# A change to a kernel

A Trainium2 kernel in raw Bass. Each change is traced through the code before it is run; then its result is given, and at the end why.

## The inputs

From the reference program:

~~~python
D_MODEL = 2048
BATCH = 1
SEQ = 128
DEPTH = 2
DEC_BATCH = 1
DEC_SEQ = 256
PAST_LEN = 128
GRID_W = 64
HEAD_DIM = 64
ATTN_W = D_MODEL // 2
N_HEADS = ATTN_W // HEAD_DIM
N_KV_HEADS = 4
GQA_GROUP = N_HEADS // N_KV_HEADS
KV_W = N_KV_HEADS * HEAD_DIM
POOL_W = D_MODEL // 4
POOL_WINDOWS = (2, 4, 8, 16)
POOL_GROUPS = len(POOL_WINDOWS)
POOL_GW = POOL_W // POOL_GROUPS
CONV_W = D_MODEL // 4
CONV_K = 31
MIX_W = ATTN_W + POOL_W + CONV_W
IN_W = ATTN_W + 2 * KV_W + POOL_W + 2 * CONV_W
WINDOW = 128
BLOCK = 128
D_FF = 4 * D_MODEL
ROPE_BASE = 10000.0
EPS = 1e-6
NEG = -1e30
kernel_name = 'hybrid_pool_swa_conformer_flow_step'
_drawn_inputs = setup_inputs
def setup_inputs(seed: int = 0) -> dict:
    key = jax.random.key(seed)
    ks = jax.random.split(key, 24)
    def nrm(k, shape, scale):
        return jax.random.normal(k, shape, jnp.float32) * scale
    return {
        'x_prompt': nrm(ks[0], (BATCH, SEQ, D_MODEL), 1.0),
        'x_sample': nrm(ks[1], (DEC_BATCH, DEC_SEQ, D_MODEL), 1.0),
        'cache_k': nrm(ks[2], (DEC_BATCH, DEPTH, PAST_LEN, N_KV_HEADS, HEAD_DIM), 1.0),
        'cache_v': nrm(ks[3], (DEC_BATCH, DEPTH, PAST_LEN, N_KV_HEADS, HEAD_DIM), 1.0),
        'c': nrm(ks[4], (DEC_BATCH, D_MODEL), 1.0),
        'c_ctx': nrm(ks[5], (D_MODEL,), 1.0),
        'w_ada': nrm(ks[6], (DEPTH, D_MODEL, 6 * D_MODEL), D_MODEL ** -0.5),
        'b_ada': nrm(ks[7], (DEPTH, 6 * D_MODEL), 0.02),
        'g_pre1': 1.0 + nrm(ks[8], (DEPTH, D_MODEL), 0.02),
        'g_post1': 1.0 + nrm(ks[9], (DEPTH, D_MODEL), 0.02),
        'g_pre2': 1.0 + nrm(ks[10], (DEPTH, D_MODEL), 0.02),
        'g_post2': 1.0 + nrm(ks[11], (DEPTH, D_MODEL), 0.02),
        'w_in': nrm(ks[12], (DEPTH, D_MODEL, IN_W), D_MODEL ** -0.5),
        'sink': nrm(ks[13], (DEPTH, N_HEADS), 0.5),
        'w_pool': nrm(ks[14], (DEPTH, POOL_GROUPS, POOL_GW, POOL_GW), POOL_GW ** -0.5),
        'pool_scale': 1.0 + nrm(ks[15], (DEPTH, POOL_W), 0.1),
        'conv_dw': nrm(ks[16], (DEPTH, CONV_K, CONV_W), CONV_K ** -0.5),
        'conv_b': nrm(ks[17], (DEPTH, CONV_W), 0.02),
        'conv_ln_g': 1.0 + nrm(ks[18], (DEPTH, CONV_W), 0.02),
        'conv_ln_b': nrm(ks[19], (DEPTH, CONV_W), 0.02),
        'w_conv_pw': nrm(ks[20], (DEPTH, CONV_W, CONV_W), CONV_W ** -0.5),
        'w_out': nrm(ks[21], (DEPTH, MIX_W, D_MODEL), MIX_W ** -0.5),
        'w_mlp1': nrm(ks[22], (DEPTH, D_MODEL, D_FF), D_MODEL ** -0.5),
        'w_mlp2': nrm(ks[23], (DEPTH, D_FF, D_MODEL), D_FF ** -0.5),
    }
def setup_inputs(seed=0):
    import zlib
    import numpy as np
    out = dict(_drawn_inputs(seed))
    spreads = {}
    factors = {'g_pre1': 2.946,
     'g_post1': 4.326,
     'g_pre2': 4.622,
     'g_post2': 4.843,
     'sink': 64.0,
     'conv_b': 7.116,
     'conv_ln_g': 8.0,
     'conv_ln_b': 8.0,
     'cache_k': 8.0,
     'cache_v': 8.0}
    for name, (base, spread) in spreads.items():
        noise = np.random.default_rng([zlib.crc32(name.encode()), seed]).standard_normal(out[name].shape)
        drawn = base * np.exp(spread * noise) if base else spread * noise
        out[name] = __import__('jax').numpy.asarray(drawn.astype(out[name].dtype))
    for name, factor in factors.items():
        out[name] = (out[name] * factor).astype(out[name].dtype)
    return out
~~~

## The kernel

This version passes the check below. Parts that the changes do not touch are left out, as marked.

~~~python
from contextlib import ExitStack
import concourse.bass as bass
from concourse import mybir
F32 = mybir.dt.float32
F32R = mybir.dt.float32r
ALU = mybir.AluOpType
ACT = mybir.ActivationFunctionType
AX_X = mybir.AxisListType.X
P = 128
D = 2048
DEPTH = 2
CTX, LAT = 128, 256
TOK = CTX + LAT
GROUPS = ((0, 0, CTX), (1, CTX, TOK))
DT = D // P
# ... lines 16 to 18 left out
TAPS = 31
CONV_UNITS = 26
# ... lines 21 to 26 left out
CHUNK = 8
CHUNKS = D_FF // P // CHUNK
NC = 512
TT = TOK // P
Q_IN, Q_OUT, Q_MLP = 0, 12, 20
Q_CHUNK = 8
Q_LAYER = Q_MLP + CHUNKS * Q_CHUNK
B_IN, B_MLP = 0, 12
# ... lines 35 to 49 left out
WIDE_BLOCKS = ({0: ((0, 20, 1), (1, 0, 2), (1, 1, 2)), 4: ((1, 8, 3), (1, 9, 3), (1, 10, 3))},
               {0: ((1, 20, 1),), 4: ()})
def half_of_quad(layer, lo, blocks=3):
    return {k: 2 * s + h for s in range(min(blocks, len(WIDE_BLOCKS[layer][lo]))) for h, k in enumerate(WIDE_QUADS[s])}
def blocks_of_chunk(layer, lo, blocks=3):
    return min(blocks, len(WIDE_BLOCKS[layer][lo]))
def turn_quad(layer, lo, blocks=3):
    n = blocks_of_chunk(layer, lo, blocks)
    return WIDE_TURNS[n - 1] if n else None
def turns_before(layer, lo, i):
    return i + (TURNS + layer * (LATE_TURNS + 1) + lo)
def wide_before(layer, lo, i, slot):
    return i * len(WIDE_BLOCKS[layer][lo]) + (ADA_WIDE * layer + 3 * lo * (1 - layer) + slot)
# ... lines 63 to 69 left out
BANK_ACC, BANK_ADA = 4, 7
# ... lines 71 to 78 left out
LAT_BANKS = ((0, 1), (2, 7), (4, 5), (6, 3))
# ... lines 80 to 84 left out
STEPS = [(pair, what) for pair in range(HEADS // 2) for what in range(3)]
LAST = len(STEPS)
AHEAD = 4
ADA_STEPS = 3 * (ADA_BLOCKS - ADA_MIX) // 2
ROW_CHUNKS = (256, 384, 512, 896)
def taps_at(u):
    done = [min(4 * TAPS, -(-4 * TAPS * max(v, 0) // CONV_UNITS)) for v in (u, u + 1)]
# ... lines 92 to 98 left out
        self.engine, self.sem, self.n = engine, sem, 0
# ... lines 100 to 107 left out
def backbone(nc, x_prompt, x_sample, cache_k, cache_v, c, c_ctx, w_ada, b_ada, g_pre1, g_post1, g_pre2,
# ... lines 109 to 111 left out
    with ctx:
# ... lines 113 to 130 left out
        h_hi = new("h_hi", [DT, TOK], F32R)
        h_lo = new("h_lo", [DT, TOK], F32R)
# ... lines 133 to 137 left out
        full = new("full", [DT, TOK])
        hid_hi = at("hid_hi", [CHUNK, TOK], F32R, t_at)
        hid_lo = at("hid_lo", [CHUNK, TOK], F32R, t_at + 4 * CHUNK * TOK)
# ... lines 141 to 179 left out
        rot = at("rot", [4, LAT], F32, t_off(prob_n))
        ck = at("ck", [256], F32, t_off(prob_n + 4 * LAT))
        k_out = at("k_out", [256], F32, t_off(prob_n + 4 * LAT + 256))
        cos_t = at("cos_t", [LAT], F32, t_off(2 * prob_n))
        sin_t = at("sin_t", [LAT], F32, t_off(2 * prob_n + LAT))
# ... lines 185 to 188 left out
        rot2 = at("rot2", [4, LAT], F32, t_off(o_pw))
# ... lines 190 to 220 left out
        ps = ctx.enter_context(nc.psum_tensor("ps", [P, 8, 512], F32))
        gate_rows = nc.dram_tensor("gate_rows", [2 * DEPTH, 2, D], F32).ap()
        def sems(names):
            return [sem(n) for n in names.split()]
        raw_landed = [sem(f"raw_landed{s}") for s in range(SLOTS)]
        ada_landed = [sem(f"ada_landed{s}") for s in range(SLOTS)]
        aside_landed = [sem(f"aside_landed{s}") for s in range(SLOTS)]
        hi_ready, lo_ready, unit_used, acc_free = sems("hi_ready lo_ready unit_used acc_free")
        acc_done, acc_added, side_done, side_free = sems("acc_done acc_added side_done side_free")
        f_done, f_added, f_squared, gates_turned, gates_copied, rows_stored, gates_landed, gate_done, coefs_ready = sems(
            "f_done f_added f_squared gates_turned gates_copied rows_stored gates_landed gate_done coefs_ready")
# ... lines 232 to 237 stand in the diff
        rows_landed, sinks_landed, consts_ready = sems("rows_landed sinks_landed consts_ready")
        prompt_landed, sample_landed = sems("prompt_landed sample_landed")
        rows_turned, cond_raw, cond_sig, cond_ready, x_turned, x_copied = sems(
            "rows_turned cond_raw cond_sig cond_ready x_turned x_copied")
        x_updated, full_ready, h_hi_ready, h_ready = sems("x_updated full_ready h_hi_ready h_ready")
        conv_w_landed, pads_ready, sig_ready, conv_ready, ln_sum, cen_ready, csq_ready, csq_used = sems(
            "conv_w_landed pads_ready sig_ready conv_ready ln_sum cen_ready csq_ready csq_used")
        glu_ready, edge_landed = sems("glu_ready edge_landed")
        masks_ready = sem("masks_ready")
        lnv_ready, lnstd_ready, ln_ready, silu_sig, conv_act, pw_ready, pw_hi, pw_done = sems(
            "lnv_ready lnstd_ready ln_ready silu_sig conv_act pw_ready pw_hi pw_done")
        pool_summed, pooled, pool_mm, pool_hi, pool_done = sems("pool_summed pooled pool_mm pool_hi pool_done")
        rope_landed, cachev_landed, kv_turned, v_ready, ck_turned, ck_taken, kd_ready, kv_out = sems(
            "rope_landed cachev_landed kv_turned v_ready ck_turned ck_taken kd_ready kv_out")
        s_ready, nb_ready, s_read, p_ready, rden_ready, pn_ready, t_ready, pt_ready, o_ready, o_taken, o_hi, o_done = sems(
            "s_ready nb_ready s_read p_ready rden_ready pn_ready t_ready pt_ready o_ready o_taken o_hi o_done")
        relu_ready, sqh_ready, hidh_ready, hid_ready, facc_zero = sems("relu_ready sqh_ready hidh_ready hid_ready facc_zero")
        y_stored, c_landed, c_turned = sems("y_stored c_landed c_turned")
        dve_chain, pool_chain = sems("dve_chain pool_chain")
        def quad(layer, phase):
            return layer * Q_LAYER + phase
        def blk(layer, phase):
            return layer * B_LAYER + phase
        def per_token(t, n, lo=0, hi=TOK):
            return t[:, lo:hi].unsqueeze(1).to_broadcast([P, n, hi - lo])
        def wide(w, j):
            return w[:, j % 4, :, :].rearrange("p a b -> p (a b)").rearrange("p (k n) -> p k n", k=2)
        def tokens(t):
            return slice(P * t, P * t + P)
        def ctx_turned(p, g):
            return 8 * (p - 1) + g + 1
# ... lines 269 to 277 stand in the diff
            def load_unit(j, q, src, skew=0):
                sp.wait_ge(lo_ready, 4 * q + (j - 3 + skew))
                sp.dma_start(raw[:, j % 4, :, :], src).then_inc(raw_landed[j % 4], 16)
            def load_wide(j, q, w, layer, row, col, wait=True):
                if wait:
# ... lines 283 to 290 left out
            def load_ada_late(b, j):
                sp.wait_ge(ada_used, wide_before(0, 4, 3, 2) * 8 + (4 * (ADA_BLOCKS + b) + j - 3))
                src = w_ada[1, 1024 * b + 2 * P * j:1024 * b + 2 * P * j + 2 * P, LATE_BLOCK * NC:LATE_BLOCK * NC + NC]
                sp.dma_start(wide(ada_raw, j), src.rearrange("(k p) n -> p k n", p=P)).then_inc(ada_landed[j], 16)
            def load_ada_wide(layer, lo, i, b, j):
                sp.wait_ge(ada_used, wide_before(layer, lo, i, 0) * 8 + (4 * (ADA_BLOCKS + b) + j - 3))
                of, begin, step = WIDE_BLOCKS[layer][lo][b // 2]
                src = w_ada[of, 1024 * (b % 2) + 2 * P * j:1024 * (b % 2) + 2 * P * j + 2 * P, bass.ds(i * (step * NC) + begin * NC, NC)]
# ... lines 299 to 301 left out
            def load_blocks(layer, w, q, col, ada, first_ada=False):
                for j in range(8):
                    load_unit(j, q, part(w, layer, 512 * (j % 4), col + UC * (j // 4)))
                    if ada is not None and j >= 4:
                        load_ada(0, ada, 0, j % 4)
                    elif ada is not None and not first_ada:
                        load_ada(0, ada - 2, 1, j)
# ... lines 309 to 399 left out
        def _(pool):
# ... lines 401 to 410 left out
            def ctx_lows(p):
                for g in range(4):
                    kts = slice(4 * g, 4 * g + 4)
# ... lines 414 to 417 left out
                    nc.gpsimd.tensor_tensor(h_lo[:, kts, tokens(0)], full[:, kts, tokens(0)], h_hi[:, kts, tokens(0)].bitcast(F32),
                                            ALU.subtract).then_inc(ctx_lo, 1)
            for layer in range(DEPTH):
                if layer == 0:
                    pool.wait_ge(h_ready, 8)
                else:
                    ctx_lows(2 * layer)
                    pool.wait_ge(ctx_lo, 4 * 2 * layer)
                    pool.wait_ge(norm_lo, 4 * 2 * layer)
# ... lines 427 to 443 left out
                pool.wait_ge(acc_free, blk(layer, 6))
# ... lines 445 to 470 left out
                done = layer * LAST
                def normalise(s):
                    n, k = (TOK if STEPS[s][1] else CTX), s % 2
                    pool.wait_ge(rden_ready, done + s + 1)
                    nc.gpsimd.tensor_tensor(prob[:, k, :, 0:n], prob[:, k, :, 0:n], rden[:, k, :].unsqueeze(2).to_broadcast([P, 2, n]),
                                            ALU.mult).then_inc(pn_ready, 1)
                def out_low(s):
                    pair, what = STEPS[s]
                    pool.wait_ge(o_hi, done + s + 1)
                    nc.gpsimd.tensor_tensor(h_lo[:, pair, tokens(what)], o_sb[:, s % 2, :], h_hi[:, pair, tokens(what)].bitcast(F32),
                                            ALU.subtract).then_inc(o_done, 1)
# ... lines 482 to 487 left out
                pool.wait_ge(ctx_lo, 4 * (2 * layer + 1))
                pool.wait_ge(norm_lo, 4 * (2 * layer + 1))
# ... lines 490 to 492 left out
        def _(act):
            def w_high(j, q, to=None):
                act.wait_ge(raw_landed[j % 4], 16 * (q + (j // 4 + 1)))
                dst = w_hi if to is None else to
                nc.scalar.activation(dst[:, j % 4, :, :], raw[:, j % 4, :, :], ACT.Copy).then_inc(hi_ready, 1)
# ... lines 498 to 526 left out
            def copy_out(pair, tile):
                nc.scalar.activation(z[:, bass.ds(tile, 2), :], ps[:, 2 * pair:2 * pair + 2, 0:TOK], ACT.Copy).then_inc(acc_free, 1)
            def two_out(tile):
                return {3: lambda: copy_out(0, tile), 7: lambda: copy_out(1, tile + 2)}
            def h_high(i):
                act.wait_ge(full_ready, i + 1)
                nc.scalar.activation(h_hi[:, 2 * i:2 * i + 2, :], full[:, 2 * i:2 * i + 2, :], ACT.Copy).then_inc(h_hi_ready, 1)
# ... lines 534 to 552 left out
            def modulate(kt, a, b, src, layer, k, shift):
                return nc.scalar.activation(full[:, kt, a:b], src, ACT.Identity, scale=coef[:, k, kt, a // P > 0:(a // P > 0) + 1],
                                            bias=mods[:, layer, shift + kt, a // P > 0:(a // P > 0) + 1])
            def modulate_ctx(p, g, *how):
                act.wait_ge(xt_ready, ctx_turned(p, g))
                for i in range(4):
                    last = modulate(4 * g + i, 0, CTX, ps[:, CTX_BANKS[g], P * i:P * i + P], *how)
                last.then_inc(full_act, 1)
            def modulate_lat(p, g, *how):
                act.wait_ge(xt_ready, lat_turned(p, g))
# ... lines 563 to 568 stand in the diff
            def high_lat(p, g):
                act.wait_ge(full_act, lat_full(p, g))
                act.wait_ge(full_dve, lat_full(p, g))
                nc.scalar.activation(h_hi[:, 4 * g:4 * g + 4, CTX:TOK], full[:, 4 * g:4 * g + 4, CTX:TOK], ACT.Copy).then_inc(norm_hi, 1)
            def close_stage(r, q, layer, k, shift):
                p, how = r + 1, (layer, k, shift)
# ... lines 575 to 581 left out
                square_x(r, 1)
                square_f(r, 3, 2)
                root_x(p, 1)
                root_f(r, 2)
                act.wait_ge(coefs_ready, 2 * r + 2)
                modulate_ctx(p, 0, *how)
# ... lines 588 to 596 stand in the diff
                act.wait_ge(unit_used, 4 * q + 4)
                w_high(3, q + 1)
                high_ctx(p, 2)
                modulate_lat(p, 2, *how)
                high_lat(p, 2)
                high_ctx(p, 3)
                modulate_lat(p, 3, *how)
                high_lat(p, 3)
# ... lines 605 to 622 left out
            for g in range(12):
                b, j = divmod(g, 4)
                act.wait_ge(x_turned, g + 1)
                nc.scalar.activation(full[:, 4 * j:4 * j + 4, P * b:P * b + P],
                                     ps[:, X_BANKS[g % 2], :].rearrange("p (t n) -> p t n", n=P), ACT.Copy).then_inc(x_copied, 1)
# ... lines 628 to 632 left out
            for layer in range(DEPTH):
# ... lines 634 to 641 left out
                else:
                    with act.Fori(0, 2) as i:
                        eight_units(quad(layer, Q_IN) + i * 2, two_out(i * 4 + CA0))
                act.wait_ge(acc_free, blk(layer, 4))
                nc.scalar.activation(z[:, CG0:CG0 + 4, :], z[:, CG0:CG0 + 4, :], ACT.Sigmoid).then_inc(sig_ready, 1)
                for k, tile in enumerate((PU0, K0, Q0)):
                    eight_units(quad(layer, Q_IN + 4) + k * 2, two_out(tile))
# ... lines 649 to 670 left out
                nc.scalar.activation(vt[:, 2, :], ps[:, 5, 0:256], ACT.Copy).then_inc(v_ready, 1)
                nc.scalar.activation(k_out[:, :], ps[:, 5, 256:512], ACT.Copy).then_inc(v_ready, 1)
                store_gates(2 * layer)
                for t in range(4):
                    act.wait_ge(pw_ready, 4 * layer + t + 1)
                    nc.scalar.activation(h_hi[:, 12 + t, :], ps[:, t, 0:TOK], ACT.Copy).then_inc(pw_hi, 1)
                done = layer * LAST
                def exps(s):
                    pair, what = STEPS[s]
                    n, k = (TOK if what else CTX), s % 2
                    act.wait_ge(nb_ready, done + s + 1)
                    if done + s >= 2:
                        act.wait_ge(t_ready, done + s - 1)
# ... lines 684 to 688 left out
                def out_high(s):
                    pair, what = STEPS[s]
                    act.wait_ge(o_taken, done + s + 1)
                    nc.scalar.activation(h_hi[:, pair, tokens(what)], o_sb[:, s % 2, :], ACT.Copy).then_inc(o_hi, 1)
                def side_copy(n, t):
                    if t < 2:
                        act.wait_ge(side_done, 8 * layer + 2 * n + t + 1)
                    else:
                        act.wait_ge(unit_used, 4 * (quad(layer, Q_OUT) + n) + 4)
# ... lines 698 to 700 left out
                    nc.scalar.activation(dst, ps[:, BANK_ACC + t, :], ACT.Copy).then_inc(side_free, 1)
# ... lines 702 to 723 left out
                def relu_out(pair, tile, ch, b):
                    hidden = ch * 4 + b
                    nc.scalar.activation(z[:, 16:18, :], ps[:, 2 * pair:2 * pair + 2, 0:TOK], ACT.Relu).then_inc(acc_free, 1)
                    act.wait_ge(acc_free, blk(layer, B_MLP + 1) + ch * B_CHUNK + b)
                    act.wait_ge(hid_ready, hidden + (32 * layer + 1))
                    nc.scalar.activation(z[:, 18:20, :], z[:, 16:18, :], ACT.Square).then_inc(sqh_ready, 1)
                    act.wait_ge(sqh_ready, hidden + (32 * layer + 1))
                    nc.scalar.activation(hid_hi[:, bass.ds(tile, 2), :], z[:, 18:20, :], ACT.Copy).then_inc(hidh_ready, 1)
# ... lines 732 to 745 left out
                act.wait_ge(hid_ready, 32 * (layer + 1) + 1)
# ... lines 747 to 754 left out
        def _(dve):
            chain = Chain(dve, dve_chain)
            nc.vector.memset(rden[:, 0, 1:2], 0.0).then_inc(hid_ready, 1)
            for i in range(TT):
                nc.vector.memset(row_sum[:, i // 2, i % 2:i % 2 + 1], 0.0).then_inc(acc_added, 1)
            def w_low(j, q, spare=False, skew=0):
                high, low = (e_hi, e_lo) if spare else (w_hi, w_lo)
                dve.wait_ge(hi_ready, 4 * q + (j + 1 + skew))
                nc.vector.tensor_tensor(low[:, j % 4, :, :], raw[:, j % 4, :, :], high[:, j % 4, :, :].bitcast(F32),
                                        ALU.subtract).then_inc(lo_ready, 1)
# ... lines 765 to 780 left out
            def products(block, b, j, mark0, turned, turns, slot):
                n, k0 = block * 2 + (ADA_BLOCKS + b), mark0 + 3 * (4 * b + j)
                begin = b % 2 == 0 and j == 0
# ... lines 784 to 815 left out
            def chunk_mods(layer, lo, i, n):
                for slot in range(n):
                    of, begin, step = WIDE_BLOCKS[layer][lo][slot]
                    block_mods(turns_before(layer, lo, i), n, slot, of, i * (4 * step) + 4 * begin)
            def eight_units(q, before=None, after=None, prefetch=8):
                for j in range(8):
# ... lines 822 to 825 left out
                    for f in (after or {}).get(j, ()):
# ... lines 827 to 865 left out
            def modulate(kt, a, b, src, layer, k, shift):
                return nc.vector.tensor_scalar(full[:, kt, a:b], src, coef[:, k, kt, a // P > 0:(a // P > 0) + 1],
                                               mods[:, layer, shift + kt, a // P > 0:(a // P > 0) + 1], ALU.mult, ALU.add)
            def modulate_ctx(p, g, *how):
                dve.wait_ge(xt_ready, ctx_turned(p, g))
                for i in range(4):
                    last = modulate(4 * g + i, 0, CTX, ps[:, CTX_BANKS[g], P * i:P * i + P], *how)
                last.then_inc(full_dve, 1)
            def modulate_lat(p, g, *how):
                dve.wait_ge(xt_ready, lat_turned(p, g))
# ... lines 876 to 881 stand in the diff
                nc.vector.tensor_tensor(h_lo[:, kts, CTX:TOK], full[:, kts, CTX:TOK], h_hi[:, kts, CTX:TOK].bitcast(F32),
                                        ALU.subtract).then_inc(norm_lo, 1)
            def last_quad(r, n):
                return quad(r // 2, Q_OUT + 4 if r % 2 == 0 else Q_MLP + (CHUNKS - 1) * Q_CHUNK + 4) + n
            def close_stage(r, before, layer, k, shift, q):
                p, how = r + 1, (layer, k, shift)
# ... lines 888 to 894 left out
                    sum_squares_x(r, t - 1)
                    sum_squares_f(r, t)
                    norm_x(p, t - 1)
                    update_x(r, t)
                dve.wait_ge(coefs_ready, 2 * r + 2)
# ... lines 900 to 908 stand in the diff
                for g in (2, 3):
                    modulate_lat(p, g, *how)
                    low_lat(p, g)
            def turned_gates(r, bank, col):
                dve.wait_ge(gates_turned, r + 1)
# ... lines 914 to 947 left out
            def rows_mods(n):
                tile = DT * (n % 2) + 4 * (n // 2)
                dve.wait_ge(ada_turned, 2 * n + 2)
                for b in range(2):
                    kts = slice(tile + 2 * b, tile + 2 * b + 2)
                    nc.vector.tensor_tensor(mods[:, 0, kts, :],
                                            ps[:, ADA_FIRST[n % 2], 4 * b:4 * b + 4].rearrange("p (t g) -> p t g", g=2),
                                            pb[:, 0, kts].unsqueeze(2).to_broadcast([P, 2, 2]), ALU.add).then_inc(mods_ready, 1)
            def first_rows(c):
                quad_kts = slice(4 * c, 4 * c + 4)
# ... lines 958 to 970 left out
                for i in (2 * c, 2 * c + 1):
                    kts = slice(2 * i, 2 * i + 2)
# ... lines 973 to 975 left out
                    nc.vector.tensor_tensor(h_lo[:, kts, :], full[:, kts, :], h_hi[:, kts, :].bitcast(F32),
                                            ALU.subtract).then_inc(h_ready, 1)
# ... lines 978 to 982 left out
            for layer in range(DEPTH):
# ... lines 984 to 1015 left out
                for i in range(3):
                    after = {j: [lambda c=c: tap(c) for c in taps_at(8 * i + j)] for j in range(8)}
# ... lines 1018 to 1027 left out
                def center():
                    dve.wait_ge(ln_sum, layer + 1)
                    chain.link(nc.vector.tensor_scalar(rstd[:, :], ps[:, BANK_SUM, 0:TOK], 1.0 / 512, None, ALU.mult))
                    nc.vector.tensor_tensor(act_in[:, :, :], conv[:, :, :], per_token(rstd, 4), ALU.subtract).then_inc(cen_ready, 1)
# ... lines 1032 to 1052 left out
                def pool_low():
                    for g in range(4):
                        dve.wait_ge(pool_hi, 4 * layer + g + 1)
                        nc.vector.scalar_tensor_tensor(out=h_lo[:, 8 + g, :], in0=ps[:, g, 0:TOK],
                                                       scalar=pa[:, layer, POOL_S + g:POOL_S + g + 1],
                                                       in1=h_hi[:, 8 + g, :].bitcast(F32), op0=ALU.mult, op1=ALU.subtract).then_inc(pool_done, 1)
# ... lines 1059 to 1081 left out
                after = {j: [lambda c=c: tap(c) for c in taps_at(24 + j)] for j in range(8)}
# ... lines 1083 to 1090 left out
                for t in range(4):
                    dve.wait_ge(pw_hi, 4 * layer + t + 1)
                    nc.vector.tensor_tensor(h_lo[:, 12 + t, :], ps[:, t, 0:TOK], h_hi[:, 12 + t, :].bitcast(F32), ALU.subtract).then_inc(pw_done, 1)
                dve.wait_ge(masks_ready, 2 * (layer + 1))
                done = layer * LAST
                def stats(s):
                    pair, what = STEPS[s]
                    k = s % 2
                    dve.wait_ge(s_ready, done + s + 1)
# ... lines 1100 to 1106 left out
                    nc.vector.tensor_tensor(sink_in[:, k, :], nbias[:, k, :], nsinks[:, layer, 2 * pair:2 * pair + 2], ALU.subtract).then_inc(nb_ready, 1)
                def denominator(s):
                    k = s % 2
                    dve.wait_ge(p_ready, done + s + 1)
                    chain.link(nc.vector.tensor_tensor(row_sum[:, k, :], row_sum[:, k, :], sink_e[:, k, :], ALU.add))
                    nc.vector.reciprocal(rden[:, k, :], row_sum[:, k, :]).then_inc(rden_ready, 1)
                def turned_out(s):
                    pair, what = STEPS[s]
                    dve.wait_ge(t_ready, done + s + 1)
# ... lines 1116 to 1120 left out
                def take_out(s):
                    dve.wait_ge(o_ready, done + s + 1)
                    if done + s >= 2:
                        dve.wait_ge(o_done, done + s - 1)
# ... lines 1125 to 1170 left out
                def hidden_low(tile, n):
                    dve.wait_ge(hidh_ready, n + 1)
                    nc.vector.tensor_tensor(hid_lo[:, bass.ds(tile, 2), :], z[:, 18:20, :], hid_hi[:, bass.ds(tile, 2), :].bitcast(F32),
                                            ALU.subtract).then_inc(hid_ready, 1)
                def ada_products(lo, i, b, j, mark0):
                    products(wide_before(layer, lo, i, 0), b, j, mark0, flipped, turns_before(layer, lo, i), b // 2)
                def add_acc(ch, n, t):
# ... lines 1178 to 1180 left out
                    if t < 2:
                        dve.wait_ge(acc_done, ch * 8 + (56 * layer + 2 * n + t + 1))
                    else:
                        dve.wait_ge(unit_used, ch * (4 * Q_CHUNK) + 4 * quad(layer, Q_MLP + 4 + n) + 4)
                    dve.wait_ge(acc_added, i + 3)
                    dst = facc[:, place(n), t, :]
                    nc.vector.tensor_tensor(dst, dst, ps[:, BANK_ACC + t, :], ALU.add).then_inc(acc_added, 1)
                last_layer = layer == DEPTH - 1
                def mlp_quad(lo, i, k, mark0, adds=None, blocks=3):
                    ch, halves = i + lo, half_of_quad(layer, lo, blocks)
                    with_products = k + 1 in halves
                    late = with_products and k >= 4
                    for j in range(4):
                        if k == 3 and j == 3:
                            hidden_low(2 * k, ch * 4 + (k + 32 * layer))
                        tail = blocks < 3 and k == 6 and not last_layer
                        if tail and j == 3:
                            early_units(ch * Q_CHUNK + quad(layer, Q_MLP + k + 2))
# ... lines 1199 to 1202 left out
                        w_low(j, ch * Q_CHUNK + quad(layer, Q_MLP + k + 1), blocks < 3 and k == 6 and j < 3,
                              TAIL_SKEW if tail and j == 3 else 0)
                        if k < 3 and j == 3:
                            hidden_low(2 * k, ch * 4 + (k + 32 * layer))
                        if with_products and not (late and j == 2):
                            ada_products(lo, i, halves[k + 1], j, mark0)
                        if k == turn_quad(layer, lo, blocks) and j == 3:
                            chunk_mods(layer, lo, i, blocks_of_chunk(layer, lo, blocks))
                r, ch = 2 * layer + 1, CHUNKS - 1
                for lo, hi in PARTS:
                    n0, marks_each = chain.n, 12 * len(half_of_quad(layer, lo))
                    with dve.Fori(0, hi - lo) as i:
                        for k in range(Q_CHUNK):
# ... lines 1216 to 1219 left out
                    chain.n = n0 + (hi - lo) * marks_each
# ... lines 1221 to 1227 left out
                for k in range(4):
                    mlp_quad(lo, ch - lo, k, n1, None, 2)
                    if k == 0:
                        turned_gates(r, BANK_ADA, 0)
                dve.wait_ge(acc_added, 84 * (layer + 1) + 3)
                for n in range(3):
# ... lines 1234 to 1236 left out
                    mlp_quad(lo, ch - lo, 4 + n, n1, add_n, 2)
# ... lines 1238 to 1240 left out
                if not last_layer:
                    close_stage(r, other_chunks, layer + 1, 0, SH1, quad(layer + 1, 0))
                else:
                    for t in range(TT):
                        add_f(r, 3, t, other_chunks)
                        gate_f(r, 3, t)
                        sum_squares_f(r, t)
                        update_x(r, t)
# ... lines 1249 to 1257 stand in the diff
                                                    start=begin and k == 0 and i == 0, stop=end and k == 3 and i == 2)
                last.then_inc(unit_used, 1)
            def unit_tok(j, q, kt, hi, lo, t, begin, end, bank=BANK_ACC, spare=False):
                high, low = (e_hi, e_lo) if spare else (w_hi, w_lo)
                for k in range(2):
                    for i, (v, w) in enumerate(((hi, high), (lo, high), (hi, low))):
                        last = nc.tensor.matmul(ps[:, bank + t, :], v[:, kt + k, tokens(t)], wide(w, j)[:, k, :],
                                                start=begin and k == 0 and i == 0, stop=end and k == 1 and i == 2)
                return last
            def unit_all(j, q, kt, hi, lo, free, done, bank=BANK_ACC):
                pe.wait_ge(lo_ready, 4 * q + (j + 1))
                for t in range(TT):
                    if j == 0:
                        free(t)
                    last = unit_tok(j, q, kt, hi, lo, t, j == 0, j == 3, bank)
                    if done and j == 3 and t < 2:
                        last.then_inc(done, 1)
                last.then_inc(unit_used, 1)
# ... lines 1276 to 1279 left out
            def close_stage(r, q, kt0, hi, lo, free, beside=None, before=None, begun=0):
                for n in range(3):
                    for j in range(0 if n else begun, 4):
                        if before:
                            before(n, j)
                        unit_all(j, q + n, kt0 + 2 * j, hi, lo, (lambda t, n=n: free(n, t)), f_done, F_BANKS[n])
                        if beside:
                            beside(n, j)
                for t in range(TT):
                    free(3, t)
                    for j in range(4):
                        if t == 0:
                            pe.wait_ge(lo_ready, 4 * (q + 3) + (j + 1) + (TAIL_SKEW if j == 3 and r < 2 * DEPTH - 1 else 0))
                        last = unit_tok(j, q + 3, kt0 + 2 * j, hi, lo, t, j == 0, j == 3, F_BANKS[3], j < 3)
# ... lines 1294 to 1296 left out
                        last.then_inc(f_done, 1)
            def keep_warm(n, bank):
                for i in range(n):
                    nc.tensor.matmul(ps[:, bank, P:2 * P], ident[:, :], cond_all[:, 0:P], start=True, stop=True)
            def turn_block(t, kt, bank, col):
# ... lines 1302 to 1308 stand in the diff
                for g in range(4):
                    for i in range(4):
                        last = turn_block(0, 4 * g + i, CTX_BANKS[g], P * i)
                    last.then_inc(xt_ready, 1)
                pe.wait_ge(mods_ready, (TURNS, TURNS + ADA_WIDE - 1, TURNS + ADA_WIDE)[p - 1])
                pe.wait_ge(gates_copied, p)
                pe.wait_ge(xn_ready, 3 * (p - 1) + 2)
                turn_lat(1, 0)
                turn_lat(1, 1)
                keep_warm(FILL, LAT_BANKS[0][0])
# ... lines 1319 to 1330 stand in the diff
                batch = 0 if w < BATCHES[1][0] else 1
                first, n = BATCHES[batch]
                begin, end = w == first and v == 0, w == first + n - 1 and v == 3
                for u in (2 * v, 2 * v + 1):
                    pe.wait_ge(ada_landed[u % 4], 16 * (2 * w + u // 4 + 1 - ADA_ASIDE))
                if begin:
# ... lines 1337 to 1340 left out
                for u in (2 * v, 2 * v + 1):
                    for k in range(2):
                        g = 2 * (u % 2) + k
                        last = nc.tensor.matmul(ps[32 * g:32 * g + 32, BANK_ADA, :], cond_at(2 * u + k, w - first),
                                                wide(ada_raw, u)[:, k, :], start=begin, stop=end)
# ... lines 1346 to 1372 left out
            def turn_sums(blocks, n):
                pe.wait_ge(sums_folded, blocks + n)
                pe.wait_ge(mods_ready, blocks + TURNS)
                moving = cond[:, :, 2:2 + 2 * n].rearrange("p (t r) m -> p r t m", r=4)
                for r in range(4):
# ... lines 1378 to 1390 stand in the diff
                        after[j]()
            pe.wait_ge(consts_ready, 3)
            pe.wait_ge(c_landed, 32)
            nc.tensor.transpose(ps[:, BANK_SUM, 0:2 * DT], c_rows[0:2 * DT, :], ident[0:2 * DT, 0:2 * DT]).then_inc(c_turned, 1)
            pe.wait_ge(cond_ready, 1)
# ... lines 1396 to 1401 left out
            def turn_first_x(g):
                b, j = divmod(g, 4)
# ... lines 1404 to 1409 left out
            def unit_rows(u, part):
# ... lines 1411 to 1413 left out
                for k, t in ((part // 2, 2 * (part % 2)), (part // 2, 2 * (part % 2) + 1)):
                    for i, (w, v) in enumerate(((w_hi, h_hi), (w_hi, h_lo), (w_lo, h_hi))):
# ... lines 1416 to 1436 left out
            for u in range(PAIRS - 2, PAIRS):
                for part in range(4):
                    unit_rows(u, part)
            for layer in range(DEPTH):
                first = layer == 0
# ... lines 1442 to 1449 stand in the diff
                else:
                    two_blocks(quad(layer, Q_IN + 4), blk(layer, B_IN + 4), after={1: lambda: turn_sums(wide_before(0, 4, 3, 2), 1)})
                    with pe.Fori(1, 3) as i:
                        two_blocks(quad(layer, Q_IN + 4) + i * 2, blk(layer, B_IN + 4) + i * 2)
                def ln_sums():
# ... lines 1455 to 1467 left out
                two_blocks(quad(layer, Q_IN + 10), blk(layer, B_IN + 10), ADA_QKV // 2 + 3 if first else None,
                           after={2: turn_then_sums, 4: ln_squares})
# ... lines 1470 to 1478 left out
                for g in range(4):
                    pe.wait_ge(acc_free, blk(layer, B_MLP) - (1 if g < 2 else 0))
# ... lines 1481 to 1493 left out
                done = layer * LAST
                def scores(s):
                    pair, what = STEPS[s]
                    a, b = (TOK - LAT, 512) if what else (0, CTX)
                    if s:
                        pe.wait_ge(s_read, done + s)
                    for e in range(2):
                        half = slice(64 * e, 64 * e + 64)
                        last = nc.tensor.matmul(ps[:, e, 0:b - a], z[half, pair, P * what:P * what + P],
                                                kd[half, pair // 2, a:b], start=True, stop=True)
                    last.then_inc(s_ready, 1)
                def turn(s):
                    pair, what = STEPS[s]
                    pe.wait_ge(pn_ready, done + s + 1)
                    if done + s >= 1:
                        pe.wait_ge(pt_ready, done + s)
                    if done + s >= 2:
                        pe.wait_ge(o_taken, done + s - 1)
# ... lines 1512 to 1516 left out
                def mix(s):
                    pair, what = STEPS[s]
                    kv = pair // 2
                    blocks = (1, 2, 3) if what else (0,)
                    pe.wait_ge(pt_ready, done + min(s + 2, LAST))
                    if done + s >= 1:
                        pe.wait_ge(o_taken, done + s)
# ... lines 1524 to 1528 left out
                def side_piece(c):
# ... lines 1530 to 1535 left out
                    last = unit_tok(j, q, 8 + 2 * j, h_hi, h_lo, t, j == 0, j == 3)
# ... lines 1537 to 1540 left out
                def out_piece(c):
                    j, t = divmod(c - 48, TT)
                    q = quad(layer, Q_OUT + 4)
                    if t == 0:
                        pe.wait_ge(lo_ready, 4 * q + (j + 1))
                        pe.wait_ge(o_done, done + 6 * (j + 1))
                    if j == 0:
                        pe.wait_ge(side_free, 12 * layer + 9 + t + 1)
                    last = unit_tok(j, q, 2 * j, h_hi, h_lo, t, j == 0, False)
# ... lines 1550 to 1553 left out
                def step(i):
# ... lines 1555 to 1557 left out
                    ada = first and i < ADA_STEPS
                    if i < LAST:
                        scores(i)
                        any_piece(2 * i + AHEAD)
                        if ada:
# ... lines 1563 to 1567 left out
                    if i < LAST + 2:
# ... lines 1569 to 1571 left out
                        if ada and what == 0:
# ... lines 1573 to 1585 left out
                    step(i)
                def out_before(n, j):
                    if n == 0:
                        pe.wait_ge(o_done, done + LAST)
                def out_taken(n, t):
                    if n > 1:
# ... lines 1592 to 1622 stand in the diff
                    if k == 0:
                        pe.wait_ge(mods_ready, TURNS + (wide_before(0, 4, 3, 0) if layer == 0 else ADA_WIDE + 4))
                        turn_gates(r, 3, BANK_ADA, 0)
                    if k == 1:
                        pe.wait_ge(gates_copied, r + 1)
                def last_hidden(n, j):
                    if n == 0:
                        pe.wait_ge(hid_ready, 32 * (layer + 1) - 3 + j + 1)
                def last_taken(n, t):
                    if n == 0:
                        pe.wait_ge(acc_added, 84 * (layer + 1) + t + 1)
                    elif n > 1:
                        pe.wait_ge(f_added, 12 * r + 3 * (n - 2) + t + 1)
                def last_beside(n, j):
                    if 4 + n == turn_quad(layer, lo, 2) and j == 2:
                        turn_sums(wide_before(layer, lo, ch - lo, 0), blocks_of_chunk(layer, lo, 2))
                close_stage(r, quad(layer, Q_MLP) + ch * Q_CHUNK + 4, 0, hid_hi, hid_lo, last_taken, last_beside, last_hidden)
# ... lines 1640 to 1644 left out
_OUTS = [(1, CTX, D), (1, LAT, D), (1, DEPTH, CTX, KV_HEADS, HD), (1, DEPTH, CTX, KV_HEADS, HD)]
def shape_tables():
# ... lines 1647 to 1649 left out
    token = np.arange(LAT)
    pos = np.stack([token // grid_w, token % grid_w]).astype(np.float32)
    cos, sin = np.empty((P, LAT), np.float32), np.empty((P, LAT), np.float32)
# ... lines 1653 to 1657 left out
    for g, w in enumerate(POOL_WINDOWS):
        for s, length in enumerate((CTX, LAT)):
# ... lines 1660 to 1679 left out
~~~

## The check

Each version is built for the chip and then run in the instruction-level simulator with its race detector on. The run must end, and the outputs must be finite and agree with the reference within bounds. A version can fail by a data race, a semaphore race, a deadlock, NaN or inf, wrong values, a read of memory that it has not written, or a refusal by the build. The simulator fills memory that was never written with NaN and refuses most reads of bytes that still belong to an earlier tile.

## Change 1, to the kernel above

~~~diff
--- before.py
+++ after.py
@@ -232,6 +232,7 @@
         sum_f_ready, std_f_ready, x_squared, sum_x_ready, std_x_ready, xn_ready = sems(
             "sum_f_ready std_f_ready x_squared sum_x_ready std_x_ready xn_ready")
         xt_ready, full_act, full_dve, norm_hi, norm_lo, ctx_hi, ctx_lo = sems("xt_ready full_act full_dve norm_hi norm_lo ctx_hi ctx_lo")
+        first_full, first_hi, first_lo = sems("first_full first_hi first_lo")
         x0_squared, x0_var, x0_std, x0_ready = sems("x0_squared x0_var x0_std x0_ready")
         ada_used, ada_copied, ada_turned, mods_ready, sums_flipped, sums_folded = sems(
             "ada_used ada_copied ada_turned mods_ready sums_flipped sums_folded")
@@ -269,9 +270,9 @@
         def lat_turned(p, g):
             return 8 * (p - 1) + 4 + g + 1
         def ctx_full(p, g):
-            return 6 * (p - 1) + g // 2 + 1
+            return 6 * (p - 1) + (1 if g < 2 else 3)
         def lat_full(p, g):
-            return 6 * (p - 1) + 2 + g + 1
+            return 6 * (p - 1) + (3 + g if g else 2)
         block = ctx.enter_context(nc.Block())
         @block.sync
         def _(sp):
@@ -563,6 +564,15 @@
                 for i in range(2):
                     last = modulate(4 * g + i, CTX, TOK, ps[:, LAT_BANKS[g][0], LAT * i:LAT * i + LAT], *how)
                 last.then_inc(full_act, 1)
+            def first_lat(p, *how):
+                act.wait_ge(xt_ready, lat_turned(p, 0))
+                modulate(0, CTX, TOK, ps[:, LAT_BANKS[0][0], 0:LAT], *how).then_inc(first_full, 1)
+                act.wait_ge(first_full, 2 * p)
+                nc.scalar.activation(h_hi[:, 0:2, CTX:TOK], full[:, 0:2, CTX:TOK], ACT.Copy).then_inc(first_hi, 1)
+                modulate(2, CTX, TOK, ps[:, LAT_BANKS[0][0], LAT:2 * LAT], *how).then_inc(full_act, 1)
+                act.wait_ge(full_act, lat_full(p, 0))
+                act.wait_ge(full_dve, lat_full(p, 0))
+                nc.scalar.activation(h_hi[:, 2:4, CTX:TOK], full[:, 2:4, CTX:TOK], ACT.Copy).then_inc(norm_hi, 1)
             def high_ctx(p, g):
                 act.wait_ge(full_dve if g % 2 else full_act, ctx_full(p, g))
                 nc.scalar.activation(h_hi[:, 4 * g:4 * g + 4, 0:CTX], full[:, 4 * g:4 * g + 4, 0:CTX], ACT.Copy).then_inc(ctx_hi, 1)
@@ -588,9 +598,8 @@
                 square_x(r, 2)
                 high_ctx(p, 0)
                 root_x(p, 2)
+                first_lat(p, *how)
                 modulate_ctx(p, 2, *how)
-                modulate_lat(p, 0, *how)
-                high_lat(p, 0)
                 high_ctx(p, 1)
                 modulate_lat(p, 1, *how)
                 high_lat(p, 1)
@@ -876,6 +885,14 @@
                 for i in range(2):
                     last = modulate(4 * g + 2 + i, CTX, TOK, ps[:, LAT_BANKS[g][1], LAT * i:LAT * i + LAT], *how)
                 last.then_inc(full_dve, 1)
+            def first_lat(p, *how):
+                dve.wait_ge(xt_ready, lat_turned(p, 0))
+                modulate(1, CTX, TOK, ps[:, LAT_BANKS[0][1], 0:LAT], *how).then_inc(first_full, 1)
+                modulate(3, CTX, TOK, ps[:, LAT_BANKS[0][1], LAT:2 * LAT], *how).then_inc(full_dve, 1)
+                for kts, ready, count, done in ((slice(0, 2), first_hi, p, first_lo), (slice(2, 4), norm_hi, 4 * p - 3, norm_lo)):
+                    dve.wait_ge(ready, count)
+                    nc.vector.tensor_tensor(h_lo[:, kts, CTX:TOK], full[:, kts, CTX:TOK], h_hi[:, kts, CTX:TOK].bitcast(F32),
+                                            ALU.subtract).then_inc(done, 1)
             def low_lat(p, g):
                 dve.wait_ge(norm_hi, 4 * (p - 1) + g + 1)
                 kts = slice(4 * g, 4 * g + 4)
@@ -900,9 +917,8 @@
                 modulate_ctx(p, 1, *how)
                 sum_squares_x(r, 2)
                 norm_x(p, 2)
+                first_lat(p, *how)
                 modulate_ctx(p, 3, *how)
-                modulate_lat(p, 0, *how)
-                low_lat(p, 0)
                 modulate_lat(p, 1, *how)
                 low_lat(p, 1)
                 w_low(3, q)
@@ -1249,9 +1265,11 @@
                     dve.wait_ge(x_updated, 36)
         @block.tensor
         def _(pe):
-            def unit(j, q, pair, kt, hi, lo, begin, end):
+            def unit(j, q, pair, kt, hi, lo, begin, end, second_half=None):
                 pe.wait_ge(lo_ready, 4 * q + (j + 1))
                 for k in range(4):
+                    if k == 2 and second_half:
+                        second_half()
                     for t in range(2):
                         for i, (w, v) in enumerate(((w_hi, hi), (w_hi, lo), (w_lo, hi))):
                             last = nc.tensor.matmul(ps[:, 2 * pair + t, 0:TOK], w[:, j % 4, k, P * t:P * t + P], v[:, kt + k, :],
@@ -1302,7 +1320,8 @@
                 return nc.tensor.matmul(ps[:, bank, col:col + P], x[:, t, P * kt:P * kt + P], diag[:, t, :], start=True, stop=True)
             def turn_lat(t, g):
                 for i in range(4):
-                    last = turn_block(t, 4 * g + i, LAT_BANKS[g][i // 2], LAT * (i % 2) + P * (t - 1))
+                    side, slot = divmod(i, 2) if g else (i % 2, i // 2)
+                    last = turn_block(t, 4 * g + i, LAT_BANKS[g][side], LAT * slot + P * (t - 1))
                 return last
             def turn_x(p):
                 pe.wait_ge(xn_ready, 3 * (p - 1) + 1)
@@ -1319,12 +1338,19 @@
                 pe.wait_ge(xn_ready, 3 * (p - 1) + 3)
                 turn_lat(2, 0).then_inc(xt_ready, 1)
                 turn_lat(2, 1).then_inc(xt_ready, 1)
+            def turn_rest(p):
                 for g in (2, 3):
                     pe.wait_ge(full_act, ctx_full(p, 2 * g - 4))
                     pe.wait_ge(full_dve, ctx_full(p, 2 * g - 3))
                     turn_lat(1, g)
                     turn_lat(2, g).then_inc(xt_ready, 1)
             def h_wait(p, j):
+                if j == 0:
+                    pe.wait_ge(ctx_lo, 4 * (p - 1) + 1)
+                    pe.wait_ge(full_act, lat_full(p, 0))
+                    pe.wait_ge(full_dve, lat_full(p, 0))
+                    pe.wait_ge(first_lo, p)
+                    return
                 pe.wait_ge(ctx_lo, 4 * (p - 1) + j + 1)
                 pe.wait_ge(norm_lo, 4 * (p - 1) + j + 1)
             def ada_pair(w, v):
@@ -1378,13 +1404,13 @@
                     last = nc.tensor.matmul(ps[32 * r:32 * r + 32, BANK_ADA, MOD:MOD + 8 * n], fold[:, :], moving[:, r, :, :],
                                             start=True, stop=True)
                 last.then_inc(ada_turned, 1)
-            def two_blocks(q, b, ada=None, ready=None, after=None):
+            def two_blocks(q, b, ada=None, ready=None, after=None, second_half=None):
                 for j in range(8):
                     if j % 4 == 0 and not (isinstance(b, int) and b + j // 4 <= 1):
                         pe.wait_ge(acc_free, b + (j // 4 - 1))
                     if ready and j < 4:
                         ready(j)
-                    unit(j, q, j // 4, 4 * (j % 4), h_hi, h_lo, j % 4 == 0, j % 4 == 3)
+                    unit(j, q, j // 4, 4 * (j % 4), h_hi, h_lo, j % 4 == 0, j % 4 == 3, second_half if j == 0 else None)
                     if ada is not None and j % 2:
                         ada_pair(ada, j // 2)
                     if after and j in after:
@@ -1442,8 +1468,9 @@
                 if first:
                     two_blocks(2, 2, ADA_CU // 2)
                 else:
-                    with pe.Fori(0, 2) as i:
-                        two_blocks(quad(layer, Q_IN) + i * 2, blk(layer, B_IN) + i * 2, None, lambda j: h_wait(2 * layer, j))
+                    two_blocks(quad(layer, Q_IN), blk(layer, B_IN), None, lambda j: h_wait(2 * layer, j),
+                               {0: lambda: turn_rest(2 * layer)}, lambda: pe.wait_ge(norm_lo, 4 * (2 * layer - 1) + 1))
+                    two_blocks(quad(layer, Q_IN + 2), blk(layer, B_IN + 2))
                 if first:
                     for i in range(3):
                         two_blocks(Q_IN + 4 + 2 * i, B_IN + 4 + 2 * i, ADA_QKV // 2 + i)
@@ -1592,31 +1619,37 @@
                         pe.wait_ge(f_added, 24 * layer + 3 * (n - 2) + t + 1)
                 close_stage(2 * layer, quad(layer, Q_OUT + 4), 0, h_hi, h_lo, out_taken, before=out_before, begun=3)
                 turn_x(2 * layer + 1)
-                def mlp_up(lo, i, k, blocks=3):
+                def mlp_up(lo, i, k, blocks=3, opening=False):
                     ch = i + lo
                     q, b = ch * Q_CHUNK + quad(layer, Q_MLP + k), ch * B_CHUNK + blk(layer, B_MLP)
                     for j in range(4):
                         if j == 0:
                             pe.wait_ge(acc_free, b + (k - 1))
-                        if k == 0:
+                        if opening:
                             h_wait(2 * layer + 1, j)
-                        unit(j, q, k % 2, 4 * j, h_hi, h_lo, j == 0, j == 3)
+                        unit(j, q, k % 2, 4 * j, h_hi, h_lo, j == 0, j == 3,
+                             (lambda: pe.wait_ge(norm_lo, 4 * (2 * layer) + 1)) if opening and j == 0 else None)
+                        if opening and j == 0:
+                            turn_rest(2 * layer + 1)
                         if k == turn_quad(layer, lo, blocks) and j == 2:
                             turn_sums(wide_before(layer, lo, i, 0), blocks_of_chunk(layer, lo, blocks))
+                def mlp_chunk(lo, i, opening=False):
+                    ch = i + lo
+                    for k in range(4):
+                        mlp_up(lo, i, k, opening=opening and k == 0)
+                    for n in range(4):
+                        q, k = ch * Q_CHUNK + quad(layer, Q_MLP + 4 + n), 4 + n
+                        for j in range(4):
+                            if n == 0:
+                                pe.wait_ge(hid_ready, ch * 4 + (32 * layer + 1 + j + 1))
+                            unit_all(j, q, 2 * j, hid_hi, hid_lo,
+                                     lambda t: pe.wait_ge(acc_added, ch * 12 + (84 * layer + 3 * n + t + 1)), acc_done)
+                            if k == turn_quad(layer, lo) and j == 2:
+                                turn_sums(wide_before(layer, lo, i, 0), blocks_of_chunk(layer, lo))
+                mlp_chunk(0, 0, True)
                 for lo, hi in PARTS:
-                    with pe.Fori(0, hi - lo) as i:
-                        ch = i + lo
-                        for k in range(4):
-                            mlp_up(lo, i, k)
-                        for n in range(4):
-                            q, k = ch * Q_CHUNK + quad(layer, Q_MLP + 4 + n), 4 + n
-                            for j in range(4):
-                                if n == 0:
-                                    pe.wait_ge(hid_ready, ch * 4 + (32 * layer + 1 + j + 1))
-                                unit_all(j, q, 2 * j, hid_hi, hid_lo,
-                                         lambda t: pe.wait_ge(acc_added, ch * 12 + (84 * layer + 3 * n + t + 1)), acc_done)
-                                if k == turn_quad(layer, lo) and j == 2:
-                                    turn_sums(wide_before(layer, lo, i, 0), blocks_of_chunk(layer, lo))
+                    with pe.Fori(0 if lo else 1, hi - lo) as i:
+                        mlp_chunk(lo, i)
                 ch, r = CHUNKS - 1, 2 * layer + 1
                 for k in range(4):
                     mlp_up(lo, ch - lo, k, 2)
~~~

### Trace

1. The diff, hunk by hunk.
- Three new semaphores: `first_full`, `first_hi`, `first_lo`.
- `ctx_full` becomes 1, 1, 3, 3 and `lat_full` becomes 2, 4, 5, 6 (plus 6(p-1)).
- ACT `first_lat`: modulates kt 0 and 2 from `LAT_BANKS[0][0]` = bank 0, copies `h_hi[0:2]` and `h_hi[2:4]`.
- ACT `close_stage`: `first_lat` runs ahead of `modulate_ctx(p, 2)`.
- DVE `first_lat`: kt 1 and 3 from bank 1, writes `h_lo[0:2]` and `h_lo[2:4]`.
- DVE `close_stage`: `first_lat` runs ahead of `modulate_ctx(p, 3)`.
- `unit` gains a hook at k == 2.
- `turn_lat`: new side and slot for g = 0.
- The g = 2, 3 turns move from `turn_x` into `turn_rest`. `h_wait(p, 0)` is new.
- `two_blocks` passes the hook at j == 0.
- Layer 1 `Q_IN`: the `Fori` is unrolled, `turn_rest(2)` runs after unit 0.
- MLP: chunk 0 is peeled, `turn_rest(2*layer+1)` runs after its first unit.

2. Layout for g = 0. `(i % 2, i // 2)` puts kt0 in bank 0 columns 0:256, kt1 in bank 1 columns 0:256, kt2 in bank 0 columns 256:512, kt3 in bank 1 columns 256:512. ACT reads kt 0 and 2 from bank 0 at `0:LAT` and `LAT:2*LAT`, and DVE reads kt 1 and 3 from bank 1. Each engine keeps its own bank and the indices agree.

3. Counts for p = 1. `full_act` order on ACT: ctx0 (1), `first_lat` (2), ctx2 (3), lat1 (4), lat2 (5), lat3 (6). `full_dve`: ctx1 (1), `first_lat` (2), ctx3 (3), lat1 to lat3 (4 to 6). These match the new functions. `first_full` gets one increment from each engine per p, and the wait is for 2p, the full count. Could p+1's increments fill p's wait? They wait on `xt_ready` of p+1, which PE gives only after `first_lo >= p`, downstream of that wait. `norm_hi` and `norm_lo` stay at four per p. The wait `4p-3` equals 4(p-1)+1, and both hooks wait on `norm_lo` for 4(p-1)+1: 1, 5 and 9 for p = 1, 2, 3.

4. Can the waits close a cycle? PE for p = 1: `turn_x` brings `xt_ready` to 6, then `h_wait(1, 0)`, unit 0, `turn_rest`.
- `ctx_lo >= 1` needs `high_ctx(1, 0)`, which comes before `first_lat` on ACT.
- `full_act`, `full_dve >= 2`, `first_lo` and `norm_lo >= 1` come from the two `first_lat` bodies, which need `xt_ready >= 5`.
- `turn_rest` g = 2 waits for 1, g = 3 waits for 3, which needs only ctx turns 3 and 4.
- ACT's `act.wait_ge(unit_used, 4 * q + 4)` stands ahead of `modulate_lat(p, 2)`. PE's unit 0 waits `lo_ready >= 4q'+1` ahead of `turn_rest`. DVE runs `w_low(3, q)` after `low_lat(p, 1)`, which needs `xt_ready >= 6` only. If that q names the quad in use, unit 0's weights came earlier and `unit_used` refers to the quad before. The values of q are left out.
The printed waits form no cycle.

5. What do the opening units write? `unit(0, q, 0, ...)` has pair 0 and writes banks 0 and 1, columns `0:TOK` = 0:384, with `start=begin and k == 0 and i == 0`. These banks hold the g = 0 turns. Before the change, `norm_lo >= 1` covered all reads of them. Now `full_act >= 2` follows ACT's kt2 modulate and `full_dve >= 2` follows DVE's kt3 modulate. `first_lo` follows `first_hi`, which follows `first_full >= 2p`, so the kt0 and kt1 reads are covered too. All four PSUM reads finish before the first matmul.

6. Does `turn_rest` disturb the open group in banks 0 and 1? The Trainium skill, page "PSUM — Partial Sum Buffer", states that a first matmul clears the written-bits only in the bank holding its output. `turn_rest` writes `LAT_BANKS[2]` = (4, 5) and `LAT_BANKS[3]` = (6, 3), so the group stays intact. Its waits on the ctx readers are the old ones with renumbered values, which step 3 confirmed. `CTX_BANKS` is left out. If a ctx group lived in bank 0 or 1, `turn_lat(1, 0)` would overwrite it with no wait on a reader, so those groups lie elsewhere.

7. Pair 1, banks 2 and 3, holds lat1 kt 4 and 5 and lat3 kt 14 and 15. PE writes it at j = 4 of `two_blocks` or at k = 1 of `mlp_up`. Both come after `h_wait(p, 3)`, which waits `norm_lo >= 4(p-1)+4`. That follows `low_lat(p, 3)`, `high_lat(p, 3)` and `full_* >= 6`. The banks are read out by then.

8. Operands of unit 0, `v[:, kt + k, :]` over all 384 tokens. The ctx columns of kt 0 to 3 are covered by `ctx_lo >= 4(p-1)+1`. The lat columns at k = 0, 1 are covered by `first_lo`, and at k = 2, 3 by the hook. Same-engine pairs:
- ACT modulates `full[0]` and copies it behind `first_full`.
- ACT modulates `full[2]` and copies it behind `full_act`.
- DVE reads `full[1]` behind `first_hi`, which follows DVE's own `first_full` increment.
- DVE reads `full[3]` behind `norm_hi`, which follows `full_dve >= 2`.
The write of `h_hi[0:2]` over earlier PE reads sits behind `xt_ready`. That increment is attached to a matmul issued later than those reads, and the PSUM page states that matmuls complete in program order.

9. Removed waits. `h_wait` used to repeat in every chunk (`k == 0`) and in the second `Fori` trip. After the first pass those waits were already met. Chunk 7's `mlp_up(lo, ch - lo, k, 2)` loses only such repeats. `h_wait(p, 0)` drops `norm_lo`, and the hook restores it.

10. Peeled loops. For layer 1, `b` is now an int, so `isinstance(b, int) and b + j // 4 <= 1` is evaluated. `blk(1, 0)` = `B_LAYER` exceeds 12, so the `acc_free` waits stay. The second call uses `Q_IN + 2` and `B_IN + 2`, the values of i = 1. `WIDE_BLOCKS` keys lo as 0 and 4, and ch = 7 is separate, so the parts cover chunks 0 to 3 and 4 to 6. `mlp_chunk(0, 0, True)` plus `Fori(1, 4)` gives chunks 0 to 3, and `Fori(0, 3)` gives 4 to 6. With i = 0 as an int, `wide_before` and `turn_sums` take plain numbers. `pe.Fori(1, 3)` shows that a start of 1 builds.

11. Later use of banks 4 to 7. `turn_sums` into bank 7 comes after `h_wait(p, 1)` has covered lat1's bank 7 reads. `unit_all` into banks 4 to 6 comes after `h_wait(p, 3)`. No memory is added. The new operands have the same forms as those of `modulate_lat`, `high_lat` and `low_lat`.

12. Weighing. No fault follows from the printed lines. The riskiest new access is unit 0's write into banks 0 and 1 while ACT and DVE may still read kt 2 and 3. The added `pe.wait_ge(full_act, lat_full(p, 0))` and `pe.wait_ge(full_dve, lat_full(p, 0))` close it. The remaining doubt is the weight-load order of step 4, in lines left out. The version is expected to pass.

Verdict before the run: it passes the check (chance of passing: 80 in 100).

### Result

The version passed the check. It also gave the right result on a Trainium2 chip.

## Why change 1 passed

A near version failed with a data race:

~~~text
PsumBankConflict: PSUM bank conflict (core 0): Activation READ(ps) and the earlier DVE READ(ps) both use PSUM bank 0, partitions 0-31, and nothing orders them: the earlier instruction is DVE instruction #625 and engine Activation is only synchronized with DVE instructions through #624.
[cut]
~~~

From that version to this one:

~~~diff
--- before.py
+++ after.py
@@ -570,5 +570,5 @@
                 act.wait_ge(first_full, 2 * p)
                 nc.scalar.activation(h_hi[:, 0:2, CTX:TOK], full[:, 0:2, CTX:TOK], ACT.Copy).then_inc(first_hi, 1)
-                modulate(2, CTX, TOK, ps[:, LAT_BANKS[0][1], 0:LAT], *how).then_inc(full_act, 1)
+                modulate(2, CTX, TOK, ps[:, LAT_BANKS[0][0], LAT:2 * LAT], *how).then_inc(full_act, 1)
                 act.wait_ge(full_act, lat_full(p, 0))
                 act.wait_ge(full_dve, lat_full(p, 0))
@@ -888,5 +888,5 @@
             def first_lat(p, *how):
                 dve.wait_ge(xt_ready, lat_turned(p, 0))
-                modulate(1, CTX, TOK, ps[:, LAT_BANKS[0][0], LAT:2 * LAT], *how).then_inc(first_full, 1)
+                modulate(1, CTX, TOK, ps[:, LAT_BANKS[0][1], 0:LAT], *how).then_inc(first_full, 1)
                 modulate(3, CTX, TOK, ps[:, LAT_BANKS[0][1], LAT:2 * LAT], *how).then_inc(full_dve, 1)
                 for kts, ready, count, done in ((slice(0, 2), first_hi, p, first_lo), (slice(2, 4), norm_hi, 4 * p - 3, norm_lo)):
@@ -1321,5 +1321,6 @@
             def turn_lat(t, g):
                 for i in range(4):
-                    last = turn_block(t, 4 * g + i, LAT_BANKS[g][i // 2], LAT * (i % 2) + P * (t - 1))
+                    side, slot = divmod(i, 2) if g else (i % 2, i // 2)
+                    last = turn_block(t, 4 * g + i, LAT_BANKS[g][side], LAT * slot + P * (t - 1))
                 return last
             def turn_x(p):
~~~

The tightest place was the new split of group 0 between ACT and DVE in `first_lat`. ACT takes kt 0 and 2, DVE takes kt 1 and 3, and both start on the same `xt_ready >= lat_turned(p, 0)` with nothing ordering their first reads. The Trainium skill, page "PSUM — Partial Sum Buffer", gives the deciding rule: two engines on one bank and quadrant at once collide, read against read and at disjoint columns included. The message applies the same rule.

The line that keeps this right is `side, slot = divmod(i, 2) if g else (i % 2, i // 2)`. It puts kt 0 and 2 in bank 0 and kt 1 and 3 in bank 1, so ACT reads only `LAT_BANKS[0][0]` and DVE only `LAT_BANKS[0][1]`.

The near version kept `LAT_BANKS[g][i // 2]`, with kt 0 and 1 both in bank 0. DVE's `modulate(1, ..., ps[:, LAT_BANKS[0][0], LAT:2 * LAT], ...)` then shared bank 0 with ACT's `modulate(0, ...)`. The message names an Activation read and an earlier DVE read on bank 0, and in `first_lat` this is the only such pair. Bank 1 had the same fault there: ACT's kt 2 read against DVE's kt 3 read, not reported. In the kernel before the change the old layout was safe because `modulate_lat` gave each engine a whole bank.

The trace in hindsight. Step 2 decided it: it placed kt 0 to 3 by `(i % 2, i // 2)` and found that each engine keeps its own bank. It did not state the collision rule, and step 12 named unit 0's write into banks 0 and 1 as the riskiest access instead, closed in step 5. One clause is false, without harm: step 4 says that the wait for 3 in `turn_rest` needs only ctx turns 3 and 4, but `full_act` and `full_dve` reach 3 only after both `first_lat` bodies, which need `xt_ready >= 5`; `turn_x` gives that before `turn_rest`. Step 4 rested on left-out values of q, step 6 on the left-out `CTX_BANKS`, and step 10 on `B_LAYER` and `PARTS`. The pass settles the weight-load doubt of step 4, since the run ended, and the race detector raised nothing on the ctx banks of step 6.

To carry over. When the evacuation of a PSUM result is re-split between ScalarE and VectorE, list the bank that each read touches and check that no bank and quadrant is read by both engines without a semaphore between them; disjoint columns do not help. Check that the matmuls writing those banks use the same new layout.
